# A change to a kernel

A Trainium2 kernel in Tile. Each change is traced through the code before it is run; then its result is given, and at the end why.

## The inputs

From the reference program:

~~~python
D_MODEL = 1024
BATCH = 1
SEQ = 512
DEPTH = 1
DEC_BATCH = 8
DEC_SEQ = 8
PAST_LEN = 1024
PAGE_SIZE = 128
N_HEADS_A = 4
HEAD_DIM_A = 128
WIDTH_A = N_HEADS_A * HEAD_DIM_A
N_HEADS_B = 8
HEAD_DIM_B = 64
WIDTH_B = N_HEADS_B * HEAD_DIM_B
MIX_WIDTH = WIDTH_A + WIDTH_B
CONV_WIDTH = 4
CONV_CH = 3 * WIDTH_A
DELTA_CHUNK = 64
DILATED_PATTERNS = ((128, 1), (512, 4), (2048, 16))
MAX_WINDOW = 2048
Q_BLOCK = 128
D_FF = 4 * D_MODEL
NORM_EPS = 1e-6
SPLIT_SIZES = (3 * WIDTH_A, WIDTH_A, N_HEADS_A, N_HEADS_A, WIDTH_B, WIDTH_B, WIDTH_B)
PROJ_COLS = sum(SPLIT_SIZES)
kernel_name = "hymba_gdn_dilated_swa_step"
_drawn_inputs = setup_inputs
def setup_inputs(seed: int = 0) -> dict:
    key = jax.random.key(seed)
    ks = jax.random.split(key, 20)
    wbuf = min(MAX_WINDOW, PAST_LEN)
    f32 = jnp.float32
    dt = jnp.exp(jax.random.uniform(ks[10], (DEPTH, N_HEADS_A), f32, np.log(1e-3), np.log(1e-1)))
    return {
        "x_prompt": jax.random.normal(ks[0], (BATCH, SEQ, D_MODEL), f32),
        "x_sample": jax.random.normal(ks[1], (DEC_BATCH, DEC_SEQ, D_MODEL), f32),
        "cache_swa_k": jax.random.normal(ks[2], (DEPTH, DEC_BATCH, wbuf, N_HEADS_B, HEAD_DIM_B), f32),
        "cache_swa_v": jax.random.normal(ks[3], (DEPTH, DEC_BATCH, wbuf, N_HEADS_B, HEAD_DIM_B), f32),
        "state_delta": 0.1 * jax.random.normal(ks[4], (DEPTH, DEC_BATCH, N_HEADS_A, HEAD_DIM_A, HEAD_DIM_A), f32),
        "state_conv": jax.random.normal(ks[5], (DEPTH, DEC_BATCH, CONV_WIDTH - 1, CONV_CH), f32),
        "norm1_g": 1.0 + 0.05 * jax.random.normal(ks[6], (DEPTH, D_MODEL), f32),
        "w_in": jax.random.normal(ks[7], (DEPTH, D_MODEL, PROJ_COLS), f32) * D_MODEL ** -0.5,
        "conv_w": jax.random.normal(ks[8], (DEPTH, CONV_WIDTH, CONV_CH), f32) * CONV_WIDTH ** -0.5,
        "a_log": jnp.log(jax.random.uniform(ks[9], (DEPTH, N_HEADS_A), f32, 1.0, 16.0)),
        "dt_bias": dt + jnp.log(-jnp.expm1(-dt)),
        "delta_norm_g": 1.0 + 0.05 * jax.random.normal(ks[11], (DEPTH, HEAD_DIM_A), f32),
        "q_norm_g": 1.0 + 0.05 * jax.random.normal(ks[12], (DEPTH, HEAD_DIM_B), f32),
        "k_norm_g": 1.0 + 0.05 * jax.random.normal(ks[13], (DEPTH, HEAD_DIM_B), f32),
        "w_o": jax.random.normal(ks[14], (DEPTH, MIX_WIDTH, D_MODEL), f32) * MIX_WIDTH ** -0.5,
        "norm2_g": 1.0 + 0.05 * jax.random.normal(ks[15], (DEPTH, D_MODEL), f32),
        "w_up": jax.random.normal(ks[16], (DEPTH, D_MODEL, D_FF), f32) * D_MODEL ** -0.5,
        "w_down": jax.random.normal(ks[17], (DEPTH, D_FF, D_MODEL), f32) * D_FF ** -0.5,
    }
def setup_inputs(seed=0):
    import zlib
    import numpy as np
    out = dict(_drawn_inputs(seed))
    spreads = {}
    factors = {'q_norm_g': 8.0, 'delta_norm_g': 2.756}
    for name, (base, spread) in spreads.items():
        noise = np.random.default_rng([zlib.crc32(name.encode()), seed]).standard_normal(out[name].shape)
        drawn = base * np.exp(spread * noise) if base else spread * noise
        out[name] = __import__('jax').numpy.asarray(drawn.astype(out[name].dtype))
    for name, factor in factors.items():
        out[name] = (out[name] * factor).astype(out[name].dtype)
    return out
~~~

## The kernel

This version passes the check below. Parts that the changes do not touch are left out, as marked.

~~~python
from collections import deque
from contextlib import ExitStack
import numpy as np
import concourse.bass as bass
import concourse.tile as tile
from concourse import mybir
from concourse._compat import with_exitstack
F32 = mybir.dt.float32
F32R = mybir.dt.float32r
AF = mybir.ActivationFunctionType
OP = mybir.AluOpType
AX = mybir.AxisListType
D, SEQ, NB, TS, PAST = 1024, 512, 8, 8, 1024
NT = SEQ + NB * TS
KT = D // 128
HA, DA, HB, DB = 4, 128, 8, 64
CC = 3 * HA * DA
# ... lines 18 to 21 left out
TT = [(0, 128), (128, 128), (256, 128), (384, 128), (512, 64)]
PATTERNS = ((128, 1), (512, 4), (2048, 16))
KROWS = [r for r in range(512) if r % 16 < TS] + list(range(512, PAST))
NK = len(KROWS)
# ... lines 26 to 32 left out
def _consts():
# ... lines 34 to 37 left out
    par, h2, qi = (p // 16) % 2, (p // 8) % 2, p % 8
# ... lines 39 to 41 left out
    for bp in range(4):
# ... lines 43 to 47 left out
    same = (tok[:, None] // 8) == (tok[None, :] // 8)
# ... lines 49 to 67 left out
_OFF, _NC = _offsets()
# ... lines 69 to 72 left out
class Flow:
# ... lines 74 to 80 left out
        self.biases = {None: 0, "fill": 60}
    def add(self, gen, bias=None, fill=False):
        self.tasks.append(Task(gen, self.now, bias, fill))
# ... lines 84 to 88 left out
    def at(self, t):
        c = self.cur
        self.do(lambda: setattr(c, "t", max(c.t, t)))
    def join(self, mark):
        c = self.cur
        self.do(lambda: setattr(c, "t", max(c.t, c.marks[mark])))
    def spawn(self, gen, bias=None):
        self.do(lambda: self.add(gen, bias))
# ... lines 97 to 147 left out
    def run(self):
        while self.tasks:
            best, key = None, None
# ... lines 151 to 157 left out
            for c in self.tasks:
                if c.queue:
                    s = self.start(c)
                    bias = self.biases[c.bias]
                    if best is None or s + bias < key:
                        best, key, at = c, s + bias, s
# ... lines 164 to 169 left out
def hymba_step(ctx: ExitStack, tc: tile.TileContext, a):
    nc = tc.nc
    fl = Flow()
    done = set()
    PSUM = bass.MemoryType.PSUM
    cap, live, pools, home = {}, {}, {}, {}
# ... lines 176 to 179 left out
    def get(use, shape, name, dt=F32):
        k = home[use]
        free = lambda: live[use] < cap[use] and live[k] < cap[k]
        while not free():
            yield free
        live[use] += 1
        live[k] += 1
        return pools[k].tile(shape, dt, name=name, tag=k, bufs=cap[k])
    def rel(*uses):
        def go():
            for u in uses:
                live[u] -= 1
                live[home[u]] -= 1
        fl.do(go)
    def sig(x):
        fl.do(lambda: done.add(x))
# ... lines 196 to 202 left out
    def mm(out, lhsT, rhs, start, stop, share=1):
        n = size(rhs) * (1 if rhs.dtype == F32R else 4)
        cost = max(n / 2.4 + 3, 108) if rhs.dtype == F32R else max(n / 2.4 + 4, 160 if n > 64 else 97)
        cost = cost if share == 1 else cost / share + 15
        fl.op("PE", (cost, n / share * lhsT.shape[0] / 128),
              lambda: nc.tensor.matmul(out, lhsT, rhs, start=start, stop=stop, skip_group_check=True))
    def tr(out, in_, k):
        fl.op("PE", (97, 230), lambda: nc.tensor.transpose(out, in_, ident[:k, :k]))
    def act(out, in_, func=AF.Copy, bias=0.0, scale=1.0, accum=None, mark=None, extra=0):
        cost = (51 if on_psum(in_) else 93) + size(in_) / 1.2 + extra
        cost += (93 if accum is not None else 0) + (93 if ap(bias) or ap(scale) else 0)
        fl.op("ACT", cost, lambda: nc.scalar.activation(out, in_, func, bias=bias, scale=scale,
                                                        accum_out=accum), mark)
# ... lines 216 to 218 left out
    def tt(out, x, y, op, mark=None):
        dve(lambda: nc.vector.tensor_tensor(out, x, y, op=op), out, x, mark=mark)
    def ts(out, x, s1, s2, op0, op1=None):
        k = {} if op1 is None else {"op1": op1}
        dve(lambda: nc.vector.tensor_scalar(out, x, s1, s2, op0=op0, **k), out, x, 61 if ap(s1) else 0, True)
    def stt(out, x, s, y, op0, op1, mark=None):
        dve(lambda: nc.vector.scalar_tensor_tensor(out, x, s, y, op0=op0, op1=op1), out, x,
            61 if ap(s) else 0, mark=mark)
    def cp(out, x, mark=None):
        dve(lambda: nc.vector.tensor_copy(out, x), out, x, 0, True, mark)
    def red(out, x):
        dve(lambda: nc.vector.tensor_reduce(out, x, axis=AX.X, op=OP.add), out, x)
    def recip(out, x):
        dve(lambda: nc.vector.reciprocal(out, x), out, x, size(x) * 7)
    def reduce2(out, x, y, scale, init, op0, op1, acc):
        dve(lambda: nc.vector.tensor_tensor_reduce(out, x, y, scale, init, op0, op1, accum_out=acc), out, x)
    def add_min(out, x, y, m):
        reduce2(out, x, y, -1.0, NEG * -4.0, OP.add, OP.min, m)
    def dot(out, x, y, acc):
        reduce2(out, x, y, 1.0, 0.0, OP.mult, OP.add, acc)
# ... lines 239 to 247 left out
    def dma(dst, src, mark=None):
        fl.op("SP", 4 * size(dst) * dst.shape[0] / 360.0, lambda: nc.sync.dma_start(dst, src), mark)
    go_on = lambda t: None
    f = lambda t: t.bitcast(F32)
    cpool = ctx.enter_context(tc.tile_pool(name="consts", bufs=1))
    bpool = ctx.enter_context(tc.tile_pool(name="big", bufs=6))
    kpool = ctx.enter_context(tc.tile_pool(name="mid", bufs=13))
    upool = ctx.enter_context(tc.tile_pool(name="low", bufs=16))
    ppool = ctx.enter_context(tc.tile_pool(name="ps", bufs=8, space=PSUM))
    dram = ctx.enter_context(tc.tile_pool(name="dr", bufs=1, space=bass.MemoryType.DRAM))
# ... lines 258 to 269 left out
    BIG, MID, ROW = [128, KT, NT], [128, 1040], [128, 612]
    ct = lambda shape, name, dt=F32: cpool.tile(shape, dt, name=name, tag=name, bufs=1)
    ctile = {"cp": ct([128, _NC["cp"]], "cp"), "c": ct([128, _NC["c"]], "c")}
    C = {k: ctile[w][:, o:o + n] for k, (w, o, n) in _OFF.items() if w in ctile}
    ident, ones = C["ident"], C["ones"]
# ... lines 275 to 291 left out
    for kind, c in order:
# ... lines 293 to 345 left out
        dma(ctile["cp"], a["cp"], go_on)
# ... lines 347 to 408 left out
    small = lambda shape, name, n=4: cpool.tile(shape, F32, name=name, tag=name, bufs=n)
    vn = [now("u", [m, 512], f"vn{t}") for t, (o, m) in enumerate(TT)]
    qkT = now("big", [128, 2, 4, NT], "qkT")
# ... lines 412 to 442 left out
    def proj_a():
        for g, n, kk in GROUPS:
            ps = []
            nch = KT // kk
            for i in range(nch):
                wh, wl = yield from take(chunk[g, i])
                for t, (o, m) in enumerate(TT):
                    if i == 0:
                        ps.append((yield from get("pa", [128, 512], "pa")))
                    for j in range(kk):
                        k = i * kk + j
                        if g == "q1":
# ... lines 455 to 457 left out
                            fl.at(xk[w][1])
                        w_h, w_l = wh[:, j * n:(j + 1) * n], wl[:, j * n:(j + 1) * n]
                        if t < 4:
                            x_h, x_l = xh[:, k, o:o + m], xl[:, k, o:o + m]
                            mm(ps[t][:, :n], x_h, w_h, k == 0, False)
                            mm(ps[t][:, :n], x_h, w_l, False, False)
                            mm(ps[t][:, :n], x_l, w_h, False, k == KT - 1)
                        else:
                            mm(ps[t][:, :n], xs2[:, k], w_h, k == 0, False)
                            mm(ps[t][:, :n], xs2[:, k], w_l, False, k == KT - 1)
                        if j % 2:
                            yield 0
                    if i == nch - 1:
                        fl.spawn(take_a(g, t, n, ps[t]))
# ... lines 472 to 474 left out
    def qk_norm(w, t):
        o, m = TT[t]
        x = nat.pop((w, t))
        s = yield from get("sq", [128, 512], "sqn")
        act(s[:m], x[:m], AF.Square)
        ss = small([128, 16], "ss", 10)
# ... lines 481 to 484 left out
        ts(ss[:m, :8], ss[:m, :8], rq1[:m, t:t + 1], EPS, OP.mult, OP.add)
        pow_m_half(ss[:m, 8:], ss[:m, :8], 8)
        yield 0
        ts(ss[:m, 8:], ss[:m, 8:], rs1[:m, t:t + 1], None, OP.mult)
        x3 = x[:m].rearrange("p (h d) -> p h d", d=DB)
        tt(x3, x3, ss[:m, 8:, None].to_broadcast([m, 8, DB]), OP.mult)
        yield 0
        p = yield from get("pt", [128, 4, 128], "qkt")
        for i in range(4):
            tr(p[:, i, :m], x[:m, i * 128:(i + 1) * 128], m)
        rel("nat")
        act(qkT[:, 0 if w == "q" else 1, :, o:o + m], p[:, :, :m], scale=gq8 if w == "q" else C["gk"])
        rel("pt")
        sig((w, t))
    def store_k():
        yield lambda: all(("k", t) in done for t in range(5))
        dma(a["kT"], qkT[:, 1])
# ... lines 502 to 513 stand in the diff
            live["unit"] += 1
            fl.spawn(unit(n), "unit")
            yield 0
    def unit(u):
        p, i = units[u]
        n = (i + 1) * 128
        rows = slice(0, 64), slice(64, 128)
        e = yield from get("ex", MID, "e")
        e = [e[:, h * 512:h * 512 + n] for h in range(2)]
        sm = small([128, 2, 4], "sm", 8)
# ... lines 524 to 526 left out
        for h in range(2):
            ps.append((yield from get("s", [128, 512], "sc")))
        sig(("s", u))
        for h in range(2):
            mm(ps[h][:, :n], qkT[rows[h], 0, p, i * 128:(i + 1) * 128], qkT[rows[h], 1, p, :n], True, True)
        yield 0
        for h in range(2):
            add_min(e[h], ps[h][:, :n], spb["t"][:, 512 - n:], sm[:, h, 0:1])
            rel("s")
            yield 0
        for h in range(2):
            act(e[h], e[h], AF.Exp, sm[:, h, 0:1], -1.0, sm[:, h, 1:2])
        yield 0
        recip(sm[:, :, 2:3], sm[:, :, 1:2])
        eT = yield from get("e", [128, 2, 4, 128], "eT")
        for h in range(2):
            ts(e[h], e[h], sm[:, h, 2:3], None, OP.mult)
# ... lines 544 to 546 left out
            pt = yield from get("pt", [128, 4, 128], "ptp")
            for j in range(i + 1):
                tr(pt[:, j], e[h][:, j * 128:(j + 1) * 128], 128)
            yield 0
            act(eT[:, h, :i + 1], pt[:, :i + 1])
            rel("pt")
# ... lines 553 to 558 left out
        for j in range(i + 1):
            for h in range(2):
                mm(pvs[p][rows[h], i], vn[j][:, (2 * p + h) * 64:(2 * p + h + 1) * 64],
# ... lines 562 to 564 left out
        fl.do(lambda: live.update(unit=live["unit"] - 1, ud=live["ud"] + 1))
        if i == 3:
            yield 0
            mh, ml = mob["t"][:, 0, p, :512], mob["t"][:, 1, p, :512]
            o = pvs.pop(p).rearrange("p a b -> p (a b)")
            act(mh, o)
# ... lines 571 to 596 stand in the diff
                r = slice(h2 * 64, h2 * 64 + 64)
                c = par * 16 + h2 * 8
                for b in range(par, NB, 2):
                    cp(qbd[r, :, b, c:c + 8], qkT[r, 0, :, 512 + b * 8:520 + b * 8], go_on)
# ... lines 601 to 685 stand in the diff
    UW = 604
    def gemm(wh, wl, x_h, x_l, nk, stride, off, after, need=None):
        for hf, (c0, c1) in enumerate(HALF):
            p = yield from get("g", [128, 288], "pg")
            for j in range(nk):
                s = slice(j * stride + off, j * stride + off + 128)
                if need and need(j, hf) not in done:
                    yield lambda: need(j, hf) in done
                mm(p, wh[:, s], x_h[:, j, c0:c1], j == 0, False)
                mm(p, wh[:, s], x_l[:, j, c0:c1], False, False)
                mm(p, wl[:, s], x_h[:, j, c0:c1], False, j == nk - 1)
                yield 0
            fl.spawn(after(hf, p))
    def proj_b():
        yield lambda: "proj_a" in done
        cap["wr"] = 2
        sil["qk"] = yield from get("big", [128, 8, NT], "silqk")
# ... lines 703 to 708 stand in the diff
                fl.spawn(conv(c, u, y), "conv")
                yield from gemm(wh, wl, xh, xl, KT, 128, 0, lambda hf, p: conv_in(c, hf, p, u))
            else:
                fl.spawn(gate(c - 12, y), "conv")
                yield from gemm(wh, wl, xh, xl, KT, 128, 0, lambda hf, p: gate_in(c - 12, hf, p))
# ... lines 714 to 716 left out
    def dest(kind, h):
        if kind < 2:
            return sil["qk"][:, 2 * h + kind]
        return sil["vz"][:, h if kind == 2 else 4 + h]
# ... lines 721 to 723 left out
    def conv_in(c, hf, p, u):
        yield lambda: "rbc" in done
        if hf == 0:
            tt(u[:, 3:291], p, rbc[:, :288], OP.mult)
        else:
            tt(u[:, 291:515], p[:, :224], rbc[:, 288:512], OP.mult)
            tt(smp(u)[:, :, 3:], by8(p[:, 224:]), by8(rbc[:, 512:]), OP.mult)
            sig(("u", c))
        rel("g")
    def conv(c, u, y):
        h, kind = divmod(c, 3)
        ct_ = kind * HA + h
# ... lines 736 to 739 left out
        w = C["cw"][:, ct_ * 4:ct_ * 4 + 4]
        act(y[:, :600], u[:, 0:600], scale=w[:, 0:1])
        for i in range(1, 4):
            yield 0
            stt(y[:, :600], u[:, i:i + 600], w[:, i:i + 1], y[:, :600], OP.mult, OP.add)
# ... lines 745 to 749 left out
        d = dest(kind, h)
        stt(d[:, :512], u[:, :512], 1.0, y[:, :512], OP.add, OP.mult)
        stt(by8(d[:, 512:]), smp(u)[:, :, :8], 1.0, smp(y)[:, :, :8], OP.add, OP.mult)
# ... lines 753 to 783 left out
        act(t0, t0, AF.Exp, scale=-1.0)
# ... lines 785 to 813 left out
    dl = dram.tile([16, 129, 128], F32, name="dl")
    dT = dram.tile([16, 129, 128], F32, name="dT")
    dU = dram.tile([16, 129, 128], F32, name="dU")
    sl = dram.tile([4, 65, 64], F32, name="sl")
    sU = dram.tile([4, 65, 64], F32, name="sU")
    def dap(t, ap_, off=0):
        return bass.AP(tensor=t.tensor, offset=t.offset + off, ap=ap_)
    def zero_fill():
# ... lines 822 to 825 left out
        for t in (dT, dU):
            dma(dap(t, [[2064, 128], [129, 16], [1, 129]]), z[:, None, :].to_broadcast([128, 16, 129]))
            yield 8000
        dma(dap(sU, [[130, 128], [1, 129]]), z)
        dma(dap(sU, [[130, 128], [1, 1]], 129), z[:, 0:1])
        rel("k")
    def gains():
        yield 2600
        ts(gq8, C["gq"], DB ** -0.5, None, OP.mult)
        ts(dgh, C["dg"], 0.5, None, OP.mult)
    chunks = lambda x: x.rearrange("p (c d) -> p c d", d=128)
    kd, L, Vb, Tm, U, AT, S = ([None] * HA for _ in range(7))
    dx = {}
    ssk, ssq, s1, s2n, sv, rk, tq, brk = (ct([128, HA, 5], n) for n in ("ssk", "ssq", "s1", "s2n", "sv", "rk", "tq", "brk"))
    sso, ro = ct([128, 5, HA], "sso"), ct([128, 5, HA], "ro")
    nc.gpsimd.memset(ssk, 1.0)
    nc.gpsimd.memset(ssq, 1.0)
    Es, dlt = [None] * HA, []
    def head_decay(h):
        yield lambda: "decay" in done
        E = yield from get("E", [128, NT], "E")
        p = yield from get("d", [128, 4, 128], "pgr")
        for c in range(4):
            tr(p[:, c], G[:, c, h:h + 1].to_broadcast([128, 128]), 128)
        ps = yield from get("x", [64, 64], "pgs")
        tr(ps, G[:64, 4, h:h + 1].to_broadcast([64, 64]), 64)
        yield 0
        E4, E1 = chunks(E[:, :512]), E[:64, 512:]
        tt(E4, p, G[:, :4, h:h + 1].to_broadcast([128, 4, 128]), OP.subtract)
        ts(E1, ps, G[:64, 4, h:h + 1], None, OP.subtract)
        rel("d", "x")
        yield 0
        for q, sc in ((AF.Abs, 1.0), (AF.Exp, -1.0)):
            act(E4, E4, q, scale=sc)
            act(E1, E1, q, scale=sc)
        Es[h] = E
        sig(("E", h))
    def head_scores(h):
        yield lambda: all(("conv", i, h) in done for i in range(2)) and ("E", h) in done
        qT, kT = sil["qk"][:, 2 * h], sil["qk"][:, 2 * h + 1]
# ... lines 866 to 892 stand in the diff
        tt(s1[:, h], brk[:, h], rk[:, h], OP.mult)
        for c in range(4):
            stt(E4[:, c], kk[:, c], s1[:, h, c:c + 1], E4[:, c], OP.mult, OP.mult)
        stt(E1, sb[:, 0], s1[:64, h, 4:5], E1, OP.mult, OP.mult)
# ... lines 897 to 903 stand in the diff
        pool_tt(at4, at4, C["mu"][:, None, :].to_broadcast([128, 4, 128]), OP.mult)
        pool_tt(AT[h][:64, 512:], AT[h][:64, 512:], C["mus"][:64], OP.mult)
        stt(s2n[:, h], s1[:, h], -1.0, eG[:, :, h], OP.mult, OP.mult)
        ts(sv[:, h], brk[:, h], 0.5, None, OP.mult)
        sig(("at", h))
    def delta_start():
        yield lambda: "proj_b" in done
        cap.update(g=2, d=5)
        fl.biases.update(unit=0)
# ... lines 913 to 919 stand in the diff
            L[h] = chunks(big0[:, 2560 + h * 512:3072 + h * 512])
# ... lines 921 to 933 stand in the diff
        qT, kT, vT = sil["qk"][:, 2 * h], sil["qk"][:, 2 * h + 1], sil["vz"][:, h]
        part = lambda x, c: x[:, c * 128:(c + 1) * 128]
        bc = lambda x: x.to_broadcast([128, 4, 128])
        p = yield from get("d", [128, 4, 128], "pvt")
        for c in range(4):
            tr(p[:, c], part(vT, c), 128)
        pss = yield from get("d", [64, 3, 128], "pss")
        for i, x in enumerate((kT, qT, vT)):
            tr(pss[:, i], x[:, 512:], 128)
        yield 0
        tt(Vb[h][:, :4], p, bc(sv[:, h, :4, None]), OP.mult)
        rel("d")
        sig(("vt", h))
        act(kd[h][:64, 4], pss[:, 0], scale=eGl[:64, 4, h:h + 1])
        act(Vb[h][:64, 4], pss[:, 2], scale=sv[:64, h, 4:5])
        scr = yield from get("t", [128, 128], "scr")
        act(scr[:64], pss[:, 1], AF.Square, accum=ssq[:64, h, 4:5])
# ... lines 951 to 954 left out
        for c in range(4):
            tr(p[:, c], part(kT, c), 128)
        yield 0
        tt(kd[h][:, :4], p, bc(eGl[:, :4, h:h + 1]), OP.mult)
# ... lines 959 to 962 left out
        for c in range(4):
            tr(p[:, c], part(qT, c), 128)
        yield 0
        for c in range(4):
            act(scr, p[:, c], AF.Square, accum=ssq[:, h, c:c + 1])
        rel("d", "t")
        ts(tq[:, h], ssq[:, h], 128 * EPS, 512 * EPS * EPS, OP.mult, OP.add)
        sig(("tq", h))
    def substitution(nb, n, src, buf):
# ... lines 972 to 974 left out
        fl.at(max(dlt))
        dma(lb, src)
        yield 0
        ts(lb, lb, -1.0, None, OP.mult)
        for i in range(1, n):
            tt(pr[:, :i, :i], lb[:, i:i + 1, :i].to_broadcast([nb, i, i]),
# ... lines 981 to 983 left out
        cp(Ut, T.rearrange("p a b -> p b a"))
        return T, Ut
    def sub_sample():
        yield lambda: all(("L", h) in done for h in range(HA))
# ... lines 988 to 990 left out
        T, Ut = yield from substitution(32, 8, dap(sl, blocks), [smp[:32, i * 64:(i + 1) * 64] for i in range(4)])
        dma(dap(sU, blocks), Ut)
        yield 0
        dma(dx["Us"], dap(sU, [[64, 64], [65 * 64, HA], [1, 64]]))
        sig("Us")
    def sub_prompt():
        yield lambda: ("L", 2) in done
# ... lines 998 to 1001 left out
        yield lambda: all(("L", h) in done for h in range(HA))
        blocks = [[16 * 129, 128], [128, 16], [1, 16]]
        T, Ut = yield from substitution(128, 16, dap(dl, blocks), buf)
        yield 0
        dma(dap(dT, blocks), T, "dT")
# ... lines 1007 to 1021 stand in the diff
        for _ in range(2):
            y = yield from get("k", MID, "Y")
            pool_set(y[:, :1024], 0.0)
            fl.do(lambda y=y: YS.append(y))
# ... lines 1026 to 1032 stand in the diff
        fl.at(ut[h])
        flat = lambda x: x.rearrange("p c d -> p (c d)")
        T, Uf, Tf = Tm[h], flat(U[h]), flat(Tm[h])
        for s in (16, 32, 64):
            blk = lambda x, o: x.rearrange("p (n o s) -> p n o s", o=2, s=s)[:, :, o, :]
            py = yield from get("d", [128, 4, 64], "py")
            for c in range(4):
                mm(py[:, c], L[h][:, c], blk(U[h][:, c], 1), True, True)
            yield 0
            ym = C[f"ym{s}"]
            n = 64 // s
            if s < 64:
                y0 = 0 if s == 16 else 512
                Y = chunks(ys[:, y0:y0 + 512])
                tt(blk(ys[:, y0:y0 + 512], 1).rearrange("p (c n) s -> p c n s", c=4),
                   py.rearrange("p c (n s) -> p c n s", s=s),
                   ym.rearrange("p (n s) -> p n s", s=s)[:, None].to_broadcast([128, 4, n, s]), OP.mult)
            else:
                Y = yield from get("t", [128, 4, 64], "Y64")
                tt(Y, py, ym[:, None, :].to_broadcast([128, 4, 64]), OP.mult)
            rel("d")
            yield 0
            pu = yield from get("d", [128, 2, 4, 64], "pu")
            for c in range(4):
                mm(pu[:, 0, c], T[:, c], blk(Y[:, c], 1) if s < 64 else Y[:, c], True, True)
            if s < 64:
                for c in range(4):
                    mm(pu[:, 1, c], Y[:, c], blk(T[:, c], 0), True, True)
            else:
                rel("t")
            yield 0
            for i, x in enumerate((Uf, Tf)[:2 if s < 64 else 1]):
                d = blk(x, 1 - i)
                tt(d, d, pu[:, i].rearrange("p c (n s) -> p (c n) s", s=s), OP.subtract)
            rel("d")
            yield 0
        fl.do(lambda: YS.append(ys))
        sig(("U", h))
# ... lines 1071 to 1075 left out
    def chain(h):
        yield lambda: ("U", h) in done and ("vb", h) in done
        qT, kT = sil["qk"][:, 2 * h], sil["qk"][:, 2 * h + 1]
        qs, vv = (dx["qv"][:, i + h * 128:i + h * 128 + 128] for i in (0, 512))
        for c in range(4):
            o = Vb[h][:, c]
            s = slice(c * 128, (c + 1) * 128)
            p = yield from get("d", [128, 4, 128], "ch")
            if c:
                mm(p[:, 0], kT[:, s], S[h], True, False)
                mm(p[:, 1], qT[:, s], S[h], False, False)
                yield 0
                act(qs, p[:, 1], scale=eG[:, c, h:h + 1], mark="qs")
                stt(o, p[:, 0], s2n[:, h, c:c + 1], o, OP.mult, OP.add)
                yield 0
            mm(p[:, 2], U[h][:, c], o, c == 0, False)
# ... lines 1092 to 1094 left out
            mm(p[:, 3], kd[h][:, c], vv, False, False)
            mm(p[:, 0], AT[h][:, s], vv, True, True)
            yield 0
            if c:
                stt(S[h], S[h], eGL[:, c, h:h + 1], p[:, 3], OP.mult, OP.add)
                tt(o, p[:, 0], qs, OP.add, "o")
            else:
                cp(S[h], p[:, 3])
                cp(o, p[:, 0], "o")
            fl.spawn(chain_end(c, h))
            yield 0
        dma(a["delta_prompt"][h], S[h])
        sig(("chain", h))
    def sample_start():
        yield lambda: "C" in done
        kq = yield from get("k", MID, "kq")
        dx["kq"] = kq[:, :1024].rearrange("p (b c) -> p b c", b=NB)
        pool_set(kq[:, :1024], 0.0)
        sig("ss")
# ... lines 1114 to 1119 stand in the diff
            yield lambda: ("cs", h - 1) in done
# ... lines 1121 to 1135 stand in the diff
        sig(("cs", h))
        o = Vb[h][:64, 4]
        if h:
            yield lambda: ("sn", h - 1) in done
        yield 0
        stt(o, p[:64, 0], s2n[:64, h, 4:5], o, OP.mult, OP.add)
        act(qs, p[64:, 0], mark="qs")
        pool_tt(SO, SO, eGLs[:, :, h:h + 1].to_broadcast([128, NB, 128]), OP.mult, "so")
        yield 0
        mm(p[:64, 2], Us[:, h], o, True, True)
# ... lines 1146 to 1148 left out
        mm(p[:64, 3], AT[h][:64, 512:], vv, True, True)
        yield 0
        stt(o, qs, eG[:64, 4, h:h + 1], p[:64, 3], OP.mult, OP.add)
# ... lines 1152 to 1154 left out
        fl.join("so")
        for i in range(2):
            vbd = yield from get("t", [64, 4, 128], "vbd")
            tt(vbd, vv[:, None, :].to_broadcast([64, 4, 128]),
               C["oh8"][:64, 4 * i:4 * i + 4, None].to_broadcast([64, 4, 128]), OP.mult)
            yield 0
            ps = yield from get("d", [128, 512], "sn")
            mm(ps, kd[h][:64, 4], vbd, True, True)
            rel("t")
            yield 0
            d = SO[:, 4 * i:4 * i + 4]
            tt(d, d, ps.rearrange("p (b v) -> p b v", b=4), OP.add)
            rel("d")
        sig(("sn", h))
        dma(a["delta_sample"][:, h], SO)
        rel("so")
    def head_out(c):
        n = 128 if c < 4 else 64
        yield lambda: all(("o", c, h) in done and ("tq", h) in done for h in range(HA)) and "moa" in dx
        moa = dx["moa"]
        o = dx["VB"][:, c]
        v = small([128, HA], "vo", 5)
        stt(v[:n], sso[:n, c], 1.0 / DA, tq[:n, :, c], OP.mult, OP.add)
# ... lines 1178 to 1180 left out
        tt(m[:n], o[:n], ro[:n, c, :, None].to_broadcast([n, HA, 128]), OP.mult)
        yield 0
        p = yield from get("d", [128, HA, 128], "po")
        for h in range(HA):
            tr(p[:, h, :n], m[:n, h], n)
        yield 0
        cols = slice(c * 128, c * 128 + n)
        stt(m[:, :, :n], p[:, :, :n], dgh, sil["vz"][:, 4:8, cols], OP.mult, OP.mult)
        rel("d")
        act(moa[:, 0, :, cols], m[:, :, :n])
        tt(moa[:, 1, :, cols], m[:, :, :n], f(moa[:, 0, :, cols]), OP.subtract)
        rel("t")
        sig(("out", c))
    def after_front():
        yield lambda: all(("conv", k, h) in done and ("gate", h) in done for k in range(3) for h in range(HA))
        dma(a["conv"], cvo)
# ... lines 1197 to 1203 stand in the diff
        dx["moa"] = yield from get("big", [128, 2, 4, NT], "moa", F32R)
    def after_delta():
        yield lambda: all(("chain", h) in done and ("sn", h) in done for h in range(HA))
        rel("k", "k", "u", "u", "u", "u", "u", "big", "big")
        yield lambda: all(("out", c) in done for c in range(5))
        rel("big")
        cap.update(g=6, wr=4, wh=3, wl=3)
        sig("delta")
    h1, hx, st2, rest = [None] * KT, {}, {}, {}
# ... lines 1213 to 1219 stand in the diff
            h1[m] = x
            sig(("res", m))
            yield 0
    def after_o(m, hf, p, last):
        if ("res", m) not in done:
            yield lambda: ("res", m) in done
        fl.at(rest[m])
        c0, c1 = HALF[hf]
        x = h1[m][:, c0:c1]
        tt(x, p, x, OP.add)
# ... lines 1230 to 1232 left out
        g = C["g2"][:, m:m + 1]
# ... lines 1234 to 1236 left out
        stt(hx["l"][:, m, c0:c1], x, g, f(xh_), OP.mult, OP.subtract)
# ... lines 1238 to 1248 left out
    def proj_o():
        yield lambda: "prompt_attn" in done and "sample_attn" in done
        for kh in (1, 0):
            if kh:
                x = mob["t"]
# ... lines 1254 to 1268 left out
    def stats2():
# ... lines 1270 to 1273 left out
        recip(R2, R2)
# ... lines 1275 to 1278 left out
    def relu2(c, i, hf, p):
# ... lines 1280 to 1283 left out
        stt(r, p, 0.0, st2["R"][:, c0:c1], OP.max, OP.mult)
        stt(q, p, 0.0, r, OP.max, OP.mult)
        rel("g")
        act(hid[c][:, 0, i, c0:c1], q)
        tt(hid[c][:, 1, i, c0:c1], q, f(hid[c][:, 0, i, c0:c1]), OP.subtract)
        rel("rq")
        sig(("hid", c, i, hf))
    def add_down(m, hf, p, last):
        c0, c1 = HALF[hf]
        tt(h1[m][:, c0:c1], p, h1[m][:, c0:c1], OP.add)
        rel("g")
        if last:
            yield 0
            dma(a["yT"][:, m, c0:c1], h1[m][:, c0:c1])
        yield 0
    def mlp_gemm():
        yield lambda: "proj_o" in done
        for kind, c in order:
            if kind == "u":
                hid[c] = yield from get("big", [128, 2, 4, NT], "hid", F32R)
            for i in range(4):
                wh, wl = yield from take(chunk[kind, c, i])
                if kind == "u":
                    need = (lambda j, hf: ("h1", j, hf)) if c == 0 else None
                    yield from gemm(wh, wl, hx["h"], hx["l"], KT, 128, 0, lambda hf, p: relu2(c, i, hf, p), need=need)
                else:
                    if i == 0:
                        yield lambda: all(("hid", c, q, hf) in done for q in range(4) for hf in range(2))
                    for j in range(2):
                        after = lambda hf, p, m=2 * i + j: add_down(m, hf, p, c == 7)
                        yield from gemm(wh, wl, hid[c][:, 0], hid[c][:, 1], 4, 256, j * 128, after)
# ... lines 1315 to 1321 stand in the diff
    fl.add(prep_x())
    fl.add(gains())
    fl.add(proj_a(), "fill", True)
    fl.add(store_k())
    fl.add(sample_attn(), "attn")
# ... lines 1327 to 1333 stand in the diff
        fl.add(head_decay(h))
    fl.add(delta_start())
    fl.add(sub_prompt())
    fl.add(sub_sample())
    for h in range(HA):
        fl.add(head_tokens(h))
    fl.add(ybufs())
    fl.add(sample_start())
    fl.add(sample_end())
    fl.add(prompt_attn())
# ... lines 1344 to 1355 stand in the diff
    fl.run()
def _c(x):
    return np.ascontiguousarray(x)
def _layout(i):
    g = {k: np.asarray(v) for k, v in i.items()}
    x = np.concatenate([g["x_prompt"].reshape(SEQ, D), g["x_sample"].reshape(NB * TS, D)])
    d = {"xT": x.T.reshape(KT, 128, NT).transpose(1, 0, 2)}
    rep = lambda v, n: np.broadcast_to(v.reshape(1, -1), (n, v.size))
    par = {
# ... lines 1365 to 1370 left out
    par.update(_C)
    for w in _NC:
        d[w] = np.concatenate([par[k] for k in _OFF if _OFF[k][0] == w], axis=1)
    w = g["w_in"][0]
    qkva, z, b, a_, qb, kb, vb = np.split(w, np.cumsum([CC, 512, 4, 4, 512, 512]), axis=1)
    qq = np.concatenate([qb, b, a_], axis=1)
# ... lines 1377 to 1389 left out
    ck = g["cache_swa_k"][0][:, KROWS].reshape(NB, 3, 256, 4, 128)
    d["ck"] = ck.transpose(0, 1, 4, 3, 2).reshape(NB, 3, 128, 1024)
    cv = g["cache_swa_v"][0][:, KROWS].reshape(NB, 3, 2, 128, 512)
    d["cv"] = cv.transpose(0, 1, 3, 2, 4).reshape(NB, 3, 128, 1024)
    d["sd"] = g["state_delta"][0].transpose(2, 1, 0, 3).reshape(128, HA, NB * 128)
    d["cvs"] = g["state_conv"][0].reshape(NB, 3, 12, 128).transpose(3, 2, 0, 1).reshape(128, 12, 24)
    return {k: _c(v) for k, v in d.items()}
_OUT = {
    "yT": (128, KT, NT), "kT": (128, 4, NT), "v_prompt": (SEQ, 512), "v_sample": (64, 512),
    "delta_prompt": (HA, 128, 128), "delta_sample": (128, HA, NB, 128),
    "conv": (128, 12, 27),
}
def kernel(**inputs):
# ... lines 1403 to 1408 left out
    for name, v in lay.items():
        arrays[f"in_{name}_dram"] = v
        args[name] = nc.dram_tensor(f"in_{name}_dram", v.shape, mybir.dt.from_np(v.dtype),
                                    kind="ExternalInput").ap()
# ... lines 1413 to 1419 left out
    cv = r["conv"]
# ... lines 1421 to 1431 left out
~~~

## The check

Each version is built for the chip and then run in the instruction-level simulator with its race detector on. The run must end, and the outputs must be finite and agree with the reference within bounds. A version can fail by a data race, a semaphore race, a deadlock, NaN or inf, wrong values, a read of memory that it has not written, or a refusal by the build. The simulator fills memory that was never written with NaN and refuses most reads of bytes that still belong to an earlier tile. Tile gives a tile its slot at its first write; tiles of one tag take their slots in the order in which the code first writes them, while other ready work may be reordered; a deadlock over slots is found when the kernel is built.

## Change 1, to the kernel above

~~~diff
--- before.py
+++ after.py
@@ -502,12 +502,11 @@
     units = [(p, i) for p in range(4) for i in range(4)]
     mob, pvs, spb = {}, {}, {}
     live["unit"] = live["ud"] = 0
-    NU, NS = 3, 16
+    NU, NS, NP = 3, 16, 5
     def prompt_attn():
         yield lambda: all((w, t) in done for w in "qkv" for t in range(4))
         mob["t"] = yield from get("big", [128, 2, 4, NT], "mob", F32R)
-        spb["S"] = yield from get("k", MID, "spb")
-        spb["t"] = spb["S"][:, 512:1024]
+        spb["t"] = yield from get("k", [128, 512], "spb")
         dma(spb["t"], a["cf"])
         for n in range(len(units)):
             yield lambda: live["unit"] < NU
@@ -571,26 +570,110 @@
             tt(ml, o, f(mh), OP.subtract)
             rel("pv")
             sig(("attn", p))
-    kvq = []
+    kvq = {}
     def kv_loader():
-        for q in range(48):
-            bp, r = divmod(q, 12)
-            kind, r = divmod(r, 6)
-            par, pc = divmod(r, 3)
-            x = yield from get("kv", MID, "kv")
-            x = x[:, :1024]
-            dma(x, a["cv" if kind else "ck"][2 * bp + par, pc], lambda t, x=x: kvq.append((x, t)))
-            yield 0
+        for kind, bp in (("k", 0), ("k", 1), ("v", 0), ("k", 2), ("v", 1), ("k", 3), ("v", 2), ("v", 3)):
+            for par in range(2):
+                for pc in range(3):
+                    x = yield from get("kv", MID, "kv")
+                    x = x[:, :1024]
+                    key = kind, bp, par, pc
+                    dma(x, a["c" + kind][2 * bp + par, pc], lambda t, x=x, key=key: kvq.update({key: (x, t)}))
+                    yield 0
         sig("kv")
+    def sample_unit(bp, qbd, sbt, sbn, msel):
+        mh, ml = mob["t"][:, 0], mob["t"][:, 1]
+        def piece(kind, par, pc, n):
+            yield lambda: (kind, bp, par, pc) in kvq
+            x, t = kvq.pop((kind, bp, par, pc))
+            fl.at(t)
+            return x.rearrange("p (a k) -> p a k", a=n)
+        s1 = yield from get("sp", [128, 512], "s1")
+        s2 = yield from get("sp", [128, 320], "s2")
+        for par in range(2):
+            for pc in range(3):
+                x = yield from piece("k", par, pc, 4)
+                for p in range(4):
+                    r = slice(p * 32, p * 32 + 32)
+                    dst = s1[r, pc * 256:pc * 256 + 256] if pc < 2 else s2[r, :256]
+                    mm(dst, qbd[:, p, 2 * bp + par], x[:, p], par == 0 and pc in (0, 2), False, 4)
+                rel("kv")
+                yield 0
+            for p in range(4):
+                mm(s2[p * 32:p * 32 + 32, 256:320], qbd[:, p, 2 * bp + par], qkT[:, 1, p, 512:], False, False, 4)
+        sig(("sa", bp))
+        e = yield from get("es", [128, 832], "es")
+        sm = small([128, 12], "sms")
+        cp(sbt[:, NK:], sbn[:, bp * 64:bp * 64 + 64])
+        add_min(e[:, :512], s1, sbt[:, :512], sm[:, 0:1])
+        add_min(e[:, 512:], s2, sbt[:, 512:], sm[:, 1:2])
+        rel("sp", "sp")
+        tt(sm[:, 2:3], sm[:, 0:1], sm[:, 1:2], OP.min)
+        yield 0
+        act(e, e, AF.Exp, sm[:, 2:3], -1.0, sm[:, 3:4])
+        yield 0
+        recip(sm[:, 4:5], sm[:, 3:4])
+        ts(sm[:, 5:9], msel, sm[:, 4:5], None, OP.mult)
+        x = yield from get("es", [128, 7, 128], "eTs")
+        p1 = yield from get("sp", [128, 4, 128], "pts1")
+        for j in range(4):
+            tr(p1[:, j], e[:, j * 128:(j + 1) * 128], 128)
+        yield 0
+        act(x[:, :4], p1)
+        rel("sp")
+        p2 = yield from get("sp", [128, 3, 128], "pts2")
+        for j in range(2):
+            tr(p2[:, j], e[:, 512 + j * 128:640 + j * 128], 128)
+        tr(p2[:64, 2], e[:, NK:], 128)
+        rel("es")
+        yield 0
+        cp(x[:, 4:6], p2[:, :2])
+        cp(x[:64, 6], p2[:64, 2])
+        rel("sp")
+        if bp:
+            yield lambda: ("sv", bp - 1) in done
+        o = yield from get("sp", [128, 2, 128], "os")
+        for par in range(2):
+            for pc in range(3):
+                v = yield from piece("v", par, pc, 2)
+                for j in range(2):
+                    for p in range(4):
+                        mm(o[p * 32:p * 32 + 32, par], x[:, 2 * pc + j, p * 32:p * 32 + 32],
+                           v[:, j, p * 128:(p + 1) * 128], par == 0 and pc == 0 and j == 0, False, 4)
+                rel("kv")
+                yield 0
+            for p in range(4):
+                mm(o[p * 32:p * 32 + 32, par], x[:64, 6, p * 32:p * 32 + 32],
+                   vn[4][:64, p * 128:(p + 1) * 128], False, False, 4)
+        rel("es")
+        sig(("sv", bp))
+        oc = small([128, 64], "oc", 2)
+        ts(oc, o[:, 0, :64], sm[:, 5:6], None, OP.mult)
+        for q in range(1, 4):
+            stt(oc, o[:, q // 2, (q % 2) * 64:(q % 2) * 64 + 64], sm[:, 5 + q:6 + q], oc, OP.mult, OP.add)
+        rel("sp")
+        yield 0
+        pt = yield from get("sp", [128, 128], "ocT")
+        tr(pt[:64], oc, 128)
+        v = pt[:64].rearrange("d (p a h q) -> d p a h q", p=4, a=2, h=2)
+        for h2 in range(2):
+            r = slice(h2 * 64, h2 * 64 + 64)
+            c = slice(512 + bp * 16, 528 + bp * 16)
+            dh = mh[r, :, c].rearrange("d p (a q) -> d p a q", a=2)
+            dl = ml[r, :, c].rearrange("d p (a q) -> d p a q", a=2)
+            act(dh, v[:, :, :, h2])
+            tt(dl, v[:, :, :, h2], f(dh), OP.subtract)
+        rel("sp")
+        sig(("so", bp))
     def sample_attn():
-        yield lambda: live["ud"] >= NS and all((w, 4) in done for w in "qkv")
+        yield lambda: live["ud"] >= NS and ("pb", NP) in done and all((w, 4) in done for w in "qkv")
         cs = yield from get("k", MID, "cs")
         dma(cs[:, :_NC["cs"]], a["cs"], "cs")
         sb, sbn, msel = (cs[:, _OFF[k][1]:_OFF[k][1] + _OFF[k][2]] for k in ("sb", "sbn", "msel"))
         sbt = cs[:, _OFF["sb"][1]:_OFF["sb"][1] + NK + 64]
         qbd = yield from get("k", [128, 4, NB, 32], "qbd")
         pool_set(qbd, 0.0)
-        fl.spawn(kv_loader())
+        fl.spawn(kv_loader(), "kv")
         yield 0
         for par in range(2):
             for h2 in range(2):
@@ -601,85 +684,11 @@
                 yield 0
         yield 200
         fl.join("cs")
-        mh, ml = mob["t"][:, 0], mob["t"][:, 1]
-        used = 0
-        def piece(a_):
-            yield lambda: len(kvq) > used
-            fl.at(kvq[used][1])
-            return kvq[used][0].rearrange("p (a k) -> p a k", a=a_)
         for bp in range(4):
-            s1 = yield from get("sp", [128, 512], "s1")
-            s2 = yield from get("sp", [128, 320], "s2")
-            for par in range(2):
-                for pc in range(3):
-                    x = yield from piece(4)
-                    for p in range(4):
-                        r = slice(p * 32, p * 32 + 32)
-                        dst = s1[r, pc * 256:pc * 256 + 256] if pc < 2 else s2[r, :256]
-                        mm(dst, qbd[:, p, 2 * bp + par], x[:, p], par == 0 and pc in (0, 2), False, 4)
-                    used += 1
-                    rel("kv")
-                    yield 0
-                for p in range(4):
-                    mm(s2[p * 32:p * 32 + 32, 256:320], qbd[:, p, 2 * bp + par], qkT[:, 1, p, 512:], False, False, 4)
-            e = yield from get("es", [128, 832], "es")
-            sm = small([128, 12], "sms")
-            cp(sbt[:, NK:], sbn[:, bp * 64:bp * 64 + 64])
-            add_min(e[:, :512], s1, sbt[:, :512], sm[:, 0:1])
-            add_min(e[:, 512:], s2, sbt[:, 512:], sm[:, 1:2])
-            rel("sp", "sp")
-            tt(sm[:, 2:3], sm[:, 0:1], sm[:, 1:2], OP.min)
-            yield 0
-            act(e, e, AF.Exp, sm[:, 2:3], -1.0, sm[:, 3:4])
-            yield 0
-            recip(sm[:, 4:5], sm[:, 3:4])
-            ts(sm[:, 5:9], msel, sm[:, 4:5], None, OP.mult)
-            x = yield from get("es", [128, 7, 128], "eTs")
-            p1 = yield from get("sp", [128, 4, 128], "pts1")
-            for j in range(4):
-                tr(p1[:, j], e[:, j * 128:(j + 1) * 128], 128)
-            p2 = yield from get("sp", [128, 3, 128], "pts2")
-            for j in range(2):
-                tr(p2[:, j], e[:, 512 + j * 128:640 + j * 128], 128)
-            tr(p2[:64, 2], e[:, NK:], 128)
-            rel("es")
-            yield 0
-            act(x[:, :4], p1)
-            cp(x[:, 4:6], p2[:, :2])
-            cp(x[:64, 6], p2[:64, 2])
-            rel("sp", "sp")
-            o = yield from get("sp", [128, 2, 128], "os")
-            for par in range(2):
-                for pc in range(3):
-                    v = yield from piece(2)
-                    for j in range(2):
-                        for p in range(4):
-                            mm(o[p * 32:p * 32 + 32, par], x[:, 2 * pc + j, p * 32:p * 32 + 32],
-                               v[:, j, p * 128:(p + 1) * 128], par == 0 and pc == 0 and j == 0, False, 4)
-                    used += 1
-                    rel("kv")
-                    yield 0
-                for p in range(4):
-                    mm(o[p * 32:p * 32 + 32, par], x[:64, 6, p * 32:p * 32 + 32],
-                       vn[4][:64, p * 128:(p + 1) * 128], False, False, 4)
-            rel("es")
-            oc = small([128, 64], "oc", 2)
-            ts(oc, o[:, 0, :64], sm[:, 5:6], None, OP.mult)
-            for q in range(1, 4):
-                stt(oc, o[:, q // 2, (q % 2) * 64:(q % 2) * 64 + 64], sm[:, 5 + q:6 + q], oc, OP.mult, OP.add)
-            rel("sp")
-            yield 0
-            pt = yield from get("sp", [128, 128], "ocT")
-            tr(pt[:64], oc, 128)
-            v = pt[:64].rearrange("d (p a h q) -> d p a h q", p=4, a=2, h=2)
-            for h2 in range(2):
-                r = slice(h2 * 64, h2 * 64 + 64)
-                c = slice(512 + bp * 16, 528 + bp * 16)
-                dh = mh[r, :, c].rearrange("d p (a q) -> d p a q", a=2)
-                dl = ml[r, :, c].rearrange("d p (a q) -> d p a q", a=2)
-                act(dh, v[:, :, :, h2])
-                tt(dl, v[:, :, :, h2], f(dh), OP.subtract)
-            rel("sp")
+            if bp:
+                yield lambda: ("sa", bp - 1) in done
+            fl.spawn(sample_unit(bp, qbd, sbt, sbn, msel), "attn")
+        yield lambda: all(("so", bp) in done for bp in range(4))
         rel("k", "k", "u")
         sig("sample_attn")
     sil = {}
@@ -703,6 +712,7 @@
         sil["vz"] = yield from get("big", [128, 8, NT], "silvz")
         for c in range(16):
             wh, wl = yield from take(chunk["b", c])
+            sig(("pb", c))
             y = yield from get("cv", ROW, "y")
             if c < 12:
                 u = yield from get("cv", ROW, "u")
@@ -866,27 +876,30 @@
         part = lambda x, c: x[:, c * 128:(c + 1) * 128]
         E4, E1 = chunks(Es[h][:, :512]), Es[h][:64, 512:]
         AT[h] = yield from get("u", [128, NT], "at")
-        scr = yield from get("t", [128, 4, 128], "scr")
+        sb = yield from get("d", [64, 2, 64], "sb")
+        p = yield from get("d", [128, 4, 128], "kp")
+        mm(sb[:, 0], kT[:, 512:], kT[:, 512:], True, True)
+        mm(sb[:, 1], kT[:, 512:], qT[:, 512:], True, True)
+        for c in range(4):
+            mm(p[:, c], part(kT, c), part(qT, c), True, True)
+        scr = AT[h][:64, 512:]
+        yield 0
+        dot(scr, sb[:, 0], ident[:64, :64], ssk[:64, h, 4:5])
+        at4 = chunks(AT[h][:, :512])
+        tt(at4, p, E4, OP.mult)
+        tt(scr, sb[:, 1], E1, OP.mult)
+        rel("d")
         kk = yield from get("d", [128, 4, 128], "kk")
-        sb = yield from get("d", [64, 2, 64], "sb")
         for c in range(4):
             mm(kk[:, c], part(kT, c), part(kT, c), True, True)
-        mm(sb[:, 0], kT[:, 512:], kT[:, 512:], True, True)
-        mm(sb[:, 1], kT[:, 512:], qT[:, 512:], True, True)
-        kp = yield from get("d", [128, 4, 128], "kp")
-        for c in range(4):
-            mm(kp[:, c], part(kT, c), part(qT, c), True, True)
+        scr = yield from get("t", [128, 4, 128], "scr")
         yield 0
         for c in range(4):
             dot(scr[:, c], kk[:, c], ident, ssk[:, h, c:c + 1])
-        dot(scr[:64, 0, :64], sb[:, 0], ident[:64, :64], ssk[:64, h, 4:5])
         rel("t")
         ts(ssk[:, h], ssk[:, h], 4 * EPS, None, OP.add)
         yield 0
         pow_m_half(rk[:, h], ssk[:, h], 5, "rk")
-        at4 = chunks(AT[h][:, :512])
-        tt(at4, kp, E4, OP.mult)
-        tt(AT[h][:64, 512:], sb[:, 1], E1, OP.mult)
         yield 0
         fl.join("rk")
         tt(brk[:, h], bet[:, :, h], rk[:, h], OP.mult)
@@ -897,7 +910,7 @@
         yield 0
         dma(dap(dl, [[128, 128], [129 * 128, 4], [1, 128]], h * 4 * 129 * 128), E4, "dl")
         dma(dap(sl, [[64, 64], [1, 64]], h * 65 * 64), E1, go_on)
-        rel("d", "d", "d", "E")
+        rel("d", "d", "E")
         fl.do(lambda c=fl.cur: dlt.append(c.marks["dl"]))
         sig(("L", h))
         yield 0
@@ -913,7 +926,7 @@
         big0 = yield from get("big", [128, 4608], "big0")
         big1 = yield from get("big", [128, 4608], "big1")
         dx["VB"] = big1[:, :2560].rearrange("p (c h d) -> p c h d", c=5, h=HA)
-        yield lambda: "S" in spb
+        St = yield from get("k", [128, 512], "S")
         dx["qv"] = yield from get("k", MID, "qv")
         for h in range(HA):
             kd[h] = chunks(big0[:, h * 640:(h + 1) * 640])
@@ -921,13 +934,8 @@
             Vb[h] = dx["VB"][:, :, h]
             Tm[h] = chunks(big1[:, 2560 + h * 512:3072 + h * 512])
             U[h] = chunks(sil["vz"][:, h, :512])
-            S[h] = spb["S"][:, h * 128:(h + 1) * 128]
+            S[h] = St[:, h * 128:(h + 1) * 128]
         sig("C")
-        for h in range(HA):
-            yield lambda: ("L", h) in done
-            dma(L[h], dap(dl, [[128, 128], [129 * 128, 4], [1, 128]], h * 4 * 129 * 128), "Lr")
-        fl.join("Lr")
-        sig("Lr")
     def head_tokens(h):
         yield lambda: "C" in done and ("at", h) in done and ("conv", 2, h) in done
         yield lambda: h == 0 or ("vt", h - 1) in done
@@ -1007,15 +1015,18 @@
         dma(dap(dU, blocks), Ut, "dT")
         rel("u", "u")
         yield lambda: "C" in done
-        for h in range(HA):
-            full = [[128, 128], [129 * 128, 4], [1, 128]]
+        full = [[128, 128], [129 * 128, 4], [1, 128]]
+        for hs in ((0, 1), (2, 3)):
+            for h in hs:
+                dma(L[h], dap(dl, full, h * 4 * 129 * 128), go_on)
             fl.join("dT")
-            dma(Tm[h], dap(dT, full, h * 4 * 129 * 128), go_on)
-        for h in range(HA):
-            if ("vt", h) not in done:
-                yield lambda: ("vt", h) in done
-            dma(U[h], dap(dU, full, h * 4 * 129 * 128), lambda t, h=h: ut.update({h: t}))
-            fl.spawn(levels(h), "levels")
+            for h in hs:
+                dma(Tm[h], dap(dT, full, h * 4 * 129 * 128), go_on)
+            for h in hs:
+                if ("vt", h) not in done:
+                    yield lambda: ("vt", h) in done
+                dma(U[h], dap(dU, full, h * 4 * 129 * 128), lambda t, h=h: ut.update({h: t}))
+                fl.spawn(levels(h), "levels")
     YS, ut = [], {}
     def ybufs():
         yield lambda: "C" in done
@@ -1026,7 +1037,7 @@
         yield lambda: all(("U", h) in done for h in range(HA))
         rel("k", "k")
     def levels(h):
-        yield lambda: "Lr" in done and YS
+        yield lambda: YS and h in ut
         while not YS:
             yield lambda: YS
         ys = YS.pop()
@@ -1114,6 +1125,14 @@
     def sample_end():
         yield lambda: ("cs", HA - 1) in done
         rel("k")
+    sos = {}
+    def load_state():
+        yield lambda: "C" in done
+        for h in range(HA):
+            x = yield from get("so", MID, "so")
+            x = x[:, :1024]
+            dma(x, a["sd"][:, h], lambda t: sos.update({h: (x.rearrange("p (b v) -> p b v", b=NB), t)}))
+            yield 0
     def chain_sample(h):
         yield lambda: "ss" in done and "Us" in done and ("vs", h) in done
         if h:
@@ -1121,15 +1140,13 @@
         qT, kT = sil["qk"][:, 2 * h, 512:], sil["qk"][:, 2 * h + 1, 512:]
         kq, Us = dx["kq"], dx["Us"]
         qs, vv = dx["smp"][:, :128], dx["smp"][:, 128:256]
-        SO = yield from get("so", MID, "so")
-        SO = SO[:, :1024]
-        dma(SO, a["sd"][:, h], "so")
-        SO = SO.rearrange("p (b v) -> p b v", b=NB)
+        yield lambda: h in sos
+        SO, at = sos[h]
         for x, o in ((kT, 0), (qT, 64)):
             d = bass.AP(tensor=kq.tensor, offset=kq.offset + o, ap=[kq.ap[0], [136, NB], [1, TS]])
             cp(d, by8(x))
         yield 0
-        fl.join("so")
+        fl.at(at)
         p = yield from get("d", [128, 4, 128], "cs")
         for b in range(NB):
             mm(p[:, 0], kq[:, b], SO[:, b], b == 0, b == NB - 1)
@@ -1197,7 +1214,7 @@
         rel("u", "u")
     def after_attn():
         yield lambda: all(("attn", p) in done for p in range(4))
-        rel("u", "u", "u", "u")
+        rel("u", "u", "u", "u", "k")
         sig("prompt_attn")
         yield lambda: "sample_attn" in done
         rel("big")
@@ -1213,7 +1230,7 @@
     R2 = ct([128, 5], "R2")
     nc.gpsimd.memset(R2, 1.0)
     def load_res():
-        yield lambda: "prompt_attn" in done
+        yield lambda: "kv" in done
         for m in range(KT):
             x = yield from get("h1", [128, NT], "h1")
             dma(x, a["xT"][:, m], lambda t, m=m: rest.update({m: t}))
@@ -1315,7 +1332,7 @@
                 rel("wh", "wl")
             if kind == "d":
                 rel("big")
-    fl.biases.update(unit=0, conv=0, cs=0, levels=0, attn=0)
+    fl.biases.update(kv=3000, unit=0, conv=0, cs=0, levels=0, attn=0)
     fl.add(load_x())
     fl.add(loader())
     fl.add(splitter())
@@ -1327,7 +1344,7 @@
     fl.add(decay())
     fl.add(zero_fill())
     fl.add(proj_b(), "fill", True)
-    fl.add(after_front())
+    fl.add(after_front(), "kv")
     for h in range(HA):
         fl.add(head_scores(h))
     for h in range(HA):
@@ -1344,12 +1361,13 @@
     fl.add(after_attn())
     for h in range(HA):
         fl.add(chain(h))
+    fl.add(load_state(), "kv")
     for h in range(HA):
         fl.add(chain_sample(h), "cs")
     for c in (4, 0, 1, 2, 3):
         fl.add(head_out(c))
     fl.add(after_delta())
-    fl.add(load_res())
+    fl.add(load_res(), "kv")
     fl.add(proj_o(), "fill", True)
     fl.add(stats2())
     fl.add(mlp_gemm(), "fill", True)
~~~

### Trace

1. The diff, hunk by hunk.
 - `NP = 5`. `spb["t"]` becomes its own [128, 512] tile on use "k".
 - `kvq` becomes a dict. `kv_loader` runs k0 k1 v0 k2 v1 k3 v2 v3, six pieces each.
 - `sample_unit` holds the old loop body on uses "sp", "es" and "kv". `sample_attn` also waits for `("pb", 5)` and spawns units.
 - `proj_b` signals `("pb", c)`.
 - `head_scores` is reordered: `sb` and `p` first, `kk` later, with AT's tail as scratch.
 - `delta_start` takes `St` on "k", and the L reload moves to `sub_prompt`.
 - `levels` waits on `ut`.
 - `load_state` prefetches the "so" tiles into `sos`.
 - `after_attn` releases one more "k". `load_res` waits for "kv". Biases change.

2. `spb` and `S`. Formerly one MID tile held `S` in columns 0:512 and `t` in 512:1024. Now `dma(spb["t"], a["cf"])` fills 512 columns, and `spb["t"][:, 512 - n:]` with n = 128..512 stays inside them. `S[h] = St[:, h*128:...]` covers 0..511. `S[h]` is first written by `cp(S[h], p[:, 3])` at c = 0, and the matmuls that read it stand under `if c:`. No unwritten byte is read.

3. Counts on "k". Gets added: `St`, one. Releases added: one in `after_attn`, for `spb`. The two "k" in `after_delta` now stand for `St` and `qv`, formerly `spb["S"]` and `qv`. Is `spb["t"]` read after its release? All four `("attn", p)` are signalled after the last `act(mh, o)`, which follows every `add_min` of that p. The count balances.

4. Key order of the loader. Unit 0 pops (k,0,0,0)..(k,0,1,2), and unit 1 starts only after `("sa", 0)`. `("v", 0)` comes third, `("k", 2)` fourth. Can the loader fill its slots with pieces whose consumer needs a later piece? v0 needs only unit 0's own exp. k2 needs `("sa", 1)`, which needs k1, already ahead. v1 needs `("sv", 0)`, which needs v0, ahead. k3 needs k2, v2 needs v1, v3 needs v2. Every consumer depends only on earlier pieces. `lambda t, x=x, key=key` binds both names.

5. Hold-and-wait on "sp" and "es". A unit holds s1 while asking for s2, and e while asking for eTs. The old loop proves at least two of each. Could unit 0 hold `o` while unit 1 holds only s1, with v0 behind k1? That needs a cap of 2 on "sp", and the cap is set in left-out lines. For "es", unit 1 reaches its `e` only after 24 piece matmuls and 8 more, while unit 0's `eTs` follows one exp; unit 2 needs k2, loaded after v0, by which time unit 1 has waited longest. The printed lines force no circle, though the caps are unseen.

6. `sbt[:, NK:]` is shared by the units. Unit 0 queues `cp`, `add_min`, `add_min` with no yield between. Unit 1's `cp` comes behind its whole score phase. With equal bias `attn`, the earlier start wins, so the three entries go out first. Tile then orders the write of unit 1 behind unit 0's read. `sms` has four buffers for four units, `oc` two, short-lived.

7. PSUM groups in `sample_unit`. s1: start at par 0, pc 0, on each 32-partition quadrant; s2: start at par 0, pc 2. The Trainium skill's PSUM page says a first matmul clears the bank's bits on the quadrants written, and later groups at clear columns overwrite. Within s1, pc 1 at par 0 writes columns 256:512 over clear bits. The extra 256:320 of s2 comes after pc 2. For `o`, par 1 columns overwrite in the same way. Units use separate tiles, so another unit's start cannot clear these bits. p1 and p2 are emptied before their `rel`.

8. End of sample attention. `all(("so", bp) in done ...)` precedes `rel("k", "k", "u")`, so `cs`, `qbd` and the `vn[4]` slot outlive all units. `mob` is likewise kept past "sample_attn", since `proj_o` still reads it.

9. `head_scores`. `scr = AT[h][:64, 512:]` is [64, 64]; `dot` writes it, then `tt(scr, sb[:, 1], E1)` overwrites it on the same engine, with Tile tracking the pair. Is E4 intact for `tt(at4, p, E4)`? The `stt(E4[:, c], kk...)` is later, and E1 likewise. The `rel("d")` stands for `p`, last read by at4. `sb[:, 0]` is read later by `stt(E1, ...)`, and the final `rel("d", "d", "E")` covers `sb` and `kk`. Gets 3, releases 3. `ssk[:, h]` gets both parts before `ts`. Each dot has one PSUM input and one SBUF input, which the vector engine may take.

10. L reload. `dl` is written per head with sync DMAs before `("L", h)`; `sub_prompt` waits for all four. The reload uses the same AP as before, `h*4*129*128` offset. `levels(h)` is spawned behind the U load of its h, after the L, T loads of its pair; head 2's L goes out before its `levels`. The skill's DMA page says same-queue DMAs are not ordered by themselves, so the T load after the `dT` store rests on Tile's dependency through the DRAM tile, and on `fl.join("dT")` only for planning. The store precedes the load in trace order, as does each L load its matmul.

11. `load_state`. `lambda t: sos.update({h: (x.rearrange...), t)})` binds `h` and `x` late. Could the callback run after h moves on? Each dma is followed by `yield 0`, and `x` changes only after the next `get`. The queue handling of Flow is partly left out, but tasks show a queue drained in order; other multi-DMA callbacks without a yield between bind by default (`h=h`). At h = 0 the callback fires with h = 0, and at h = 3 the final value is 3. `rel("so")` stays at the end of each `chain_sample`, so head 2's tile comes when an earlier one is freed. Its consumers run in head order, matching load order.

12. `load_res` on "kv": the loader is spawned only with `ud >= 16`, so it starts later than formerly in practice. `("pb", 5)` depends on `proj_a`, the weights and the "cv" and "big" tiles, none of which needs sample attention on the printed lines.

13. Weighing. No wrong index, lost release or unwritten read was met. The riskiest new accesses are the late-bound callback of `load_state`, closed by its `yield 0`, and overlapping units on "sp"/"es", whose caps are unseen; a deadlock there is the main remaining danger. The forecast is a pass.

Verdict before the run: it passes the check (chance of passing: 77 in 100).

### Result

The version passed the check.

## Why change 1 passed

A near version deadlocked:

~~~text
DeadlockException: Deadlock detected!
Tile es_2180 (needed by I-2192, InstCustomDveAnt from kernel.py::234) is waiting for a slot of tag 'K' of pool 'mid' (bufs=13); all of that tag's slots are held by cs_1960, kv_2151, kv_2159, kv_2165, kv_2171, kv_2178, qbd_1961, wh_1974, wh_2087, wl_1975, wl_2088, wr_2006, wr_2097.
If the tiles on a line above must be live at the same time, raise bufs= for their tag or give some of them another tag.
  line 1433, in kernel: with _tile.TileContext(nc) as tc:
~~~

From that version to this one:

~~~diff
--- before.py
+++ after.py
@@ -598,5 +598,5 @@
                     dst = s1[r, pc * 256:pc * 256 + 256] if pc < 2 else s2[r, :256]
                     mm(dst, qbd[:, p, 2 * bp + par], x[:, p], par == 0 and pc in (0, 2), False, 4)
-                    rel("kv")
+                rel("kv")
                 yield 0
             for p in range(4):
@@ -641,5 +641,5 @@
                         mm(o[p * 32:p * 32 + 32, par], x[:, 2 * pc + j, p * 32:p * 32 + 32],
                            v[:, j, p * 128:(p + 1) * 128], par == 0 and pc == 0 and j == 0, False, 4)
-                    rel("kv")
+                rel("kv")
                 yield 0
             for p in range(4):
~~~

`get` lets a tile through on `live[use] < cap[use] and live[k] < cap[k]`, and `rel` lowers both counts, so every get may have at most one release, and needs that one where a later get is to have its place. This rule comes from the code. The rewritten `kv_loader` makes 8 × 2 × 3 = 48 gets of "kv". In `sample_unit`, `rel("kv")` stands after the inner loops, once per piece: 6 score pieces and 6 value pieces per unit, times 4 units, is 48.

In the near version the first `rel("kv")` sat inside `for p in range(4)`, four releases per score piece. The second sat inside `for j in range(2)`, two per value piece. That makes 24 × 4 + 24 × 2 = 144 releases for 48 gets. The counts fell below the tiles really held, so `get` admitted tiles with no slot free.

The message shows it: `es_2180` waits for tag 'K' (bufs=13), whose slots hold cs, qbd, five kv, two wh, two wl and two wr, 13 in all. Likely the waiting instruction is an `add_min` writing `e`, the first write of an "es" tile. The message does not say which unit it belongs to; if it is unit 0, the score-phase releases alone sufficed. The held kv tiles likely have readers that come later. The order k0 k1 v0 k2 v1 k3 v2 v3 also holds, since each consumer needs only earlier pieces.

On a chip. No chip run of this version is shown, and a pass in the simulator leaves that open.

The trace in hindsight. The forecast was right. Steps 4 and 5 carried the argument for the new pipeline: load order and hold-and-wait. Neither paired the "kv" gets with their releases, 48 against 48, which is what the near version broke. Step 13's "No wrong index, lost release or unwritten read" is therefore true, but it was not earned for "kv"; steps 3 and 9 did such counts for "k" and "d".

Step 5 rested on caps in left-out lines and step 11 on left-out queue handling of Flow. The pass settles both for this build: no slot cycle over "sp" or "es", and the late-bound `h` and `x` of `load_state` gave right values. Step 12's view that `("pb", NP)` closes no cycle is settled too.

To carry over. When a change moves acquire and release lines into new generators or loops, multiply out gets and releases per use over all trips; a release one indentation deeper lets the hand-kept count fall below the slots truly held.
